# Decoder step: norm, attention, convolution, gated branch merge and feed-forward

A Trainium2 kernel in Tile, and a series of changes to it. Each change is traced through the code, then its result is given.

Weights arrive as units through the wr ring, are split into F32R hi and lo halves, mostly in the wh and wl rings, and are multiplied by three TensorE matmuls per product; `unit` and `ahead` keep a short queue of fetched units. The convolution loop runs projections while `tick` advances the attention generators and the previous convolution, and the results go to the DRAM tile outs. Most gate and feed-forward projections use `seven`, a seven-product block scheme on halved units, with PSUM pairs from pools that are opened and closed around each phase. The branches are then merged under the gates, projected by the U_O units and passed through the feed-forward part. Tile gives slots at first write and generates the semaphores, and from the gate phase on `keep_in_program_order` fixes the order of the matmuls issued through `matmul`.

## The inputs

The reference program's inputs, by name, type and shape:

~~~text
x_prompt: float32 [1, 1024, 1024]
x_sample: float32 [8, 4, 1024]
cache_k_win: float32 [1, 8, 1024, 4, 64]
cache_v_win: float32 [1, 8, 1024, 4, 64]
state_conv: float32 [1, 8, 2, 512]
g_pre_mix: float32 [1, 1024]
g_post_mix: float32 [1, 1024]
g_pre_ffn: float32 [1, 1024]
g_post_ffn: float32 [1, 1024]
w_in: float32 [1, 1024, 6912]
a_ln_g: float32 [1, 512]
a_ln_b: float32 [1, 512]
a_ws: float32 [1, 4, 128, 128]
a_bs: float32 [1, 4, 128]
c_conv_w: float32 [1, 3, 512]
c_conv_b: float32 [1, 512]
w_br_a: float32 [1, 512, 1024]
w_br_b: float32 [1, 256, 1024]
w_br_c: float32 [1, 512, 1024]
b_gate: float32 [1, 3072]
w_o: float32 [1, 1024, 1024]
w_ff_gate: float32 [1, 1024, 2816]
w_ff_up: float32 [1, 1024, 2816]
w_ff_down: float32 [1, 2816, 1024]
~~~

## The kernel

This version passes the check below. Parts that the changes do not touch are left out, as marked.

~~~python
from contextlib import ExitStack, nullcontext
from itertools import chain
import concourse.bass as bass
import concourse.tile as tile
from concourse import mybir
from concourse._compat import with_exitstack
F32 = mybir.dt.float32
F32R = mybir.dt.float32r
AF = mybir.ActivationFunctionType
ALU = mybir.AluOpType
AX = mybir.AxisListType
P = 128
D = 1024
KD = D // P
TP = 1024
TS = 32
T = TP + TS
NB = 3
BW = T // NB
PB = (BW, BW, TP - 2 * BW)
LW = BW
QW = T // 4
QP = 288
H = 64
NKV = 4
AW = 512
FF = 2816
NF = FF // P
DIL = (1, 4, 16)
EPS = 1e-6
NEG = -1.0e30
REFETCH = 4
NKS = 672
SLOPES = [[2.0 ** (-8.0 * (g * NKV + h + 1) / 12.0) * DIL[g] for h in range(NKV)] for g in range(3)]
U_K, U_UA, U_Q, U_C, U_G = 0, 2, 6, 12, 24
U_BA, U_BC, U_BB = 48, 52, 56
U_O, U_FF = 58, 66
N_UNITS = U_FF + 2 * NF
NP = NF // 2
NC = (NP + 1) // 2
def _unit_order():
    n = [(u, False) for u in range(U_G)]
    n[U_UA + 1] = (U_UA + 1, True)
    n += [(u, False) for u in (U_G, U_G + 1, )]
    n += [(U_BA, False), (U_BB, False), (U_BA + 1, False), (U_BA + 2, False), (U_BB + 1, False), (U_BA + 3, False)]
    n += [(u, False) for u in range(U_BC, U_BC + 4)]
    n += [(U_O + f, f >= REFETCH) for f in range(KD)]
    n += [(U_O + f, False) for f in range(REFETCH)] * 3
    return n
@with_exitstack
def tile_decoder_step(ctx: ExitStack, tc: tile.TileContext, i, o):
    nc = tc.nc
    SB, PS = bass.MemoryType.SB, bass.MemoryType.PSUM
    cp = ctx.enter_context(tc.tile_pool(name="cp", bufs=1))
    up = ctx.enter_context(tc.tile_pool(name="up", bufs=32))
    wp = ctx.enter_context(tc.tile_pool(name="wp", bufs=3))
    sp = ctx.enter_context(tc.tile_pool(name="sp", bufs=2))
    front = ExitStack()
    vp = front.enter_context(tc.tile_pool(name="vp", bufs=3))
    banked = ExitStack()
    pp = banked.enter_context(tc.tile_pool(name="pp", bufs=2, space=PS))
    dp = ctx.enter_context(tc.tile_pool(name="dp", bufs=1, space=bass.MemoryType.DRAM))
    serial = [0]
    def nm(s):
        serial[0] += 1
        return f"{s}_{serial[0]}"
    def U(dt=F32, w=T):
        return up.tile([P, w], dt, tag="U", name=nm("U"))
    def V(dt=F32):
        return vp.tile([P, T], dt, tag="V", name=nm("V"))
    banks = {"mm": 2, "s": 4, "t": 1, "o": 1}
    turn = [0]
    def psum(tag=None):
        if tag is None:
            turn[0] += 1
            tag = ("mm", "s", "s")[turn[0] % 3]
        return pp.tile([P, 512], F32, tag=tag, name=nm(tag), bufs=banks[tag])
    def norm_bank():
        return psum("t")
    def const(name, shape, src=None, dt=F32):
        t = cp.tile(shape, dt, tag=name, name=name)
        if src is not None:
            fill(t, src)
        return t
    def small(shape, tag, bufs=2, dt=F32):
        return sp.tile(shape, dt, tag=tag, name=nm(tag), bufs=bufs)
    def tmp(tag="ta"):
        return small([P, 2 * QW], tag, 3)
    def claim(*tiles):
        for t in tiles:
            nc.gpsimd.memset(t[:, :1].bitcast(F32), 0.0)
    def split(x, hi, lo, eng=None):
        nc.scalar.copy(hi, x)
        (eng or nc.vector).tensor_tensor(out=lo, in0=x, in1=hi.bitcast(F32), op=ALU.subtract)
    as_written = [False]
    def matmul(*a, **k):
        ins = nc.tensor.matmul(*a, **k)
        return tc.keep_in_program_order(ins) if as_written[0] else ins
    def mm3(out, w, x, start, stop, onto=False):
        matmul(out, w[0], x[0], start=start, stop=False, skip_group_check=onto)
        matmul(out, w[0], x[1], start=False, stop=False, skip_group_check=onto)
        matmul(out, w[1], x[0], start=False, stop=stop, skip_group_check=onto)
    order = _unit_order()
    ready, fetched, pace = [], [0], [None]
    def load(n):
        raw = wp.tile([P, 1024], F32, tag="wr", name=nm("wr"), bufs=3)
        pace[0] = nc.sync.dma_start(out=raw, in_=i["w"][n])
        return raw
    def fill(out, in_):
        with tc.issue_after(pace[0].ins):
            nc.sync.dma_start(out=out, in_=in_)
    def fetch(n, spare=False, raw=None):
        raw = raw or load(n)
        if spare:
            kept = U_O <= n < U_O + REFETCH + 2
            hi, lo = (V(F32R) if kept else U(F32R))[:, :1024], (V(F32R) if n == U_O + REFETCH else U(F32R))[:, :1024]
        else:
            hi = wp.tile([P, 1024], F32R, tag="wh", name=nm("wh"), bufs=3)
            lo = wp.tile([P, 1024], F32R, tag="wl", name=nm("wl"), bufs=3)
        split(raw, hi, lo)
        return hi, lo
    def ahead(n):
        while len(ready) < n and fetched[0] < len(order):
            m, spare = order[fetched[0]]
            ready.append((m, fetch(m, spare)))
            fetched[0] += 1
    def unit(n, more=1):
        ahead(1 + more)
        m, halves = ready.pop(0)
        assert m == n, (m, n)
        return halves
    def bs(b):
        return slice(b * BW, (b + 1) * BW)
# ... lines 134 to 137 left out
    last = nc.scalar.activation(small([P, 12], "r4")[:, :4], ones[:, :4], AF.Square)
    def rstd(*sums, out=None, soon=True):
        w = sums[0].shape[-1]
        n = w // 32
        ps = norm_bank()
        with tc.high_priority() if soon else nullcontext():
            for q, s in enumerate(sums):
                matmul(ps[:, :w], ones, s, start=q == 0, stop=q == len(sums) - 1)
        t = tmp("tb")[:, :w]
        nc.vector.transpose(t, ps[:, :w])
        r = small([P, 12], "r4")[:, :n]
# ... lines 149 to 158 left out
    G_PM, G_QM, G_PF, G_QF, V_BG, V_CW, V_CB = 0, 8, 16, 24, 32, 56, 68
    def vec(off):
        return vecs[:, off : off + 1]
    h_hi = [U(F32R) for _ in range(KD)]
    h_lo = [U(F32R) for _ in range(KD)]
    def load_blk(src, parts=1, ts=None):
        ts = ts or [U() for _ in range(3)]
        for q in range(3):
            n = min(3, KD - 3 * q)
            step = n if parts == 1 else 1
            for c in range(0, n, step):
                nc.sync.dma_start(
                    out=ts[q][:, c * BW : (c + step) * BW], in_=src[:, 3 * q + c : 3 * q + c + step, :]
                )
        return ts
    def blk(ts, k):
        return ts[k // 3][:, (k % 3) * BW : (k % 3 + 1) * BW]
    def first_sums(xt):
        sums = []
        for q in range(2):
            ssum = small([P, LW], "ssum", 3)[:, :BW]
            for k in range(4 * q, 4 * q + 4):
                sq = ssum if k % 4 == 0 else tmp()[:, :BW]
                nc.scalar.activation(sq, blk(xt, k), AF.Square)
                if k % 4:
                    nc.vector.tensor_add(ssum, ssum, sq)
            sums.append(ssum)
        return sums
    def proj(w, b, ps):
        for k in range(KD):
            c = slice(k * P, (k + 1) * P)
            mm3(
                ps[:, :BW],
                (w[0][:, c], w[1][:, c]),
                (h_hi[k][:, bs(b)], h_lo[k][:, bs(b)]),
                k == 0,
                k == KD - 1,
            )
# ... lines 197 to 200 left out
    def then(f, *args):
        with tc.issue_after(after[0]):
            return f(*args)
    def scale_in(xt, k0, k1):
        for k in range(k0, k1):
            x, hi, lo = blk(xt, k), h_hi[k][:, bs(0)], h_lo[k][:, bs(0)]
            with tc.issue_after(after[0]):
                last = nc.scalar.activation(hi, x, AF.Copy, scale=vec(G_PM + k))
            after[0] = last.ins
            nc.vector.scalar_tensor_tensor(
                out=lo, in0=x, scalar=vec(G_PM + k), in1=hi.bitcast(F32), op0=ALU.mult, op1=ALU.subtract
            )
    def rows_norm(b, xt):
        rstd(*then(first_sums, xt), out=rb[:, bs(b)], soon=False)
    h_dram = dp.tile([P, KD, T], F32, tag="h_dram", name="h_dram")
    def normed(b, xt):
        for k in range(KD):
            x = blk(xt, k)
            nc.vector.scalar_tensor_tensor(
                out=x, in0=x, scalar=vec(G_PM + k), in1=rb[:, bs(b)], op0=ALU.mult, op1=ALU.mult
            )
            split(x, h_hi[k][:, bs(b)], h_lo[k][:, bs(b)])
# ... lines 223 to 230 left out
    raw = [wp.tile([P, 1024], F32, tag="wr", name=nm("wr"), bufs=3)]
# ... lines 232 to 237 left out
    w4 = [[wp.tile([P, 1024], F32R, tag=t, name=nm(t), bufs=3) for t in ("wh", "wl")]]
# ... lines 239 to 270 left out
    HV = (AW + 256) // 2
    def wv_half(c):
        wv = []
        for k2 in range(KD // 2):
            raw = wp.tile([P, 1024], F32, tag="wr", name=nm("wr"), bufs=3)
            nc.sync.dma_start(out=raw[:, : 2 * HV], in_=i["wv"][c, k2])
            hi, lo = U(F32R), U(F32R)
            split(raw[:, : 2 * HV], hi[:, : 2 * HV], lo[:, : 2 * HV])
            for q in range(2):
                wv.append((hi[:, q * HV : (q + 1) * HV], lo[:, q * HV : (q + 1) * HV]))
        return wv
    hs = wp.tile([P, 1024], F32R, tag="wh", name=nm("wh"), bufs=3)
# ... lines 283 to 289 left out
    v_dram = dp.tile([TP, 256], F32, tag="v_dram", name="v_dram")
    v_smp = const("v_smp", [TS, 256])
    gv = [U(F32, 1024) for _ in range(5)]
    def gvt(n):
        return gv[n // 2][:, (n % 2) * AW : (n % 2 + 1) * AW]
    mv = const("mv", [P, 9, 2])
    nc.vector.memset(mv, 1.0)
    def va_stats(n, rows):
        st = small([P, 6], "bst")
        nc.vector.bn_stats(out=st[:rows], in_=gvt(n)[:rows])
        nc.vector.bn_aggr(out=mv[:rows, n, :], in_=st[:rows])
# ... lines 301 to 389 left out
    outs = dp.tile([10, P, T], F32, tag="outs", name="outs")
# ... lines 391 to 415 left out
    st_dram = dp.tile([TP, 3, 8], F32, tag="st_dram", name="st_dram")
    oT = [[None, None] for _ in range(3)]
    def regroup(dst, ps, g, b):
        d, n0, n = DIL[g], b * BW, PB[b]
        nc.vector.tensor_scalar(
            out=dst[:, :TP].rearrange("p (c a) -> p c a", c=d)[:, :, n0 // d : (n0 + n) // d],
            in0=ps[:, :n].rearrange("p (a c) -> p c a", c=d),
            scalar1=H ** -0.5,
            scalar2=None,
            op0=ALU.mult,
        )
# ... lines 427 to 574 left out
    def sample_set(se):
# ... lines 576 to 583 left out
        for _ in range(3):
            yield
        pa, pb = psum("s"), psum("s")
        rows = [slice(32 * j, 32 * j + 32) for j in range(4)]
        qb = [qs[:, hp, bg * 4 + j, :] for j in range(4)]
        for j, r in enumerate(rows):
            nc.tensor.matmul(
                pa[r, :512], qb[j], kv[j // 2][:, (j % 2) * 512 : (j % 2 + 1) * 512], start=True, stop=True
            )
        for j, r in enumerate(rows):
            nc.tensor.matmul(pb[r, :P], qb[j], kv[2][:, j * P : (j + 1) * P], start=True, stop=True)
        for j, r in enumerate(rows):
            nc.tensor.matmul(pb[r, P : P + TS], qb[j], kS[:, hp, :], start=True, stop=True)
        s = msk
        m0 = small([P, 1], "m0")
        m = stS[:, 0, se : se + 1]
        nc.vector.tensor_tensor_reduce(
            out=s[:, :512], in0=pa, in1=msk[:, :512], scale=1.0, scalar=-3.0e38,
            op0=ALU.add, op1=ALU.max, accum_out=m0,
        )
        nc.vector.tensor_tensor_reduce(
            out=s[:, 512:NKS], in0=pb[:, :160], in1=msk[:, 512:NKS], scale=1.0, scalar=m0,
            op0=ALU.add, op1=ALU.max, accum_out=m,
        )
        nm_ = small([P, 1], "nms")
        nc.vector.tensor_scalar(out=nm_, in0=m, scalar1=-1.0, scalar2=None, op0=ALU.mult)
        nc.scalar.activation(
            s[:, :NKS], s[:, :NKS], AF.Exp, bias=nm_, accum_out=stS[:, 1, se : se + 1]
        )
        yield
        pT = U()
        tp = psum("t")
        for c in range(4):
            nc.tensor.transpose(tp[:, c * P : (c + 1) * P], s[:, c * P : (c + 1) * P], ident)
        nc.vector.tensor_copy(pT[:, :512], tp)
        tp = psum("t")
        nc.tensor.transpose(tp[:, :P], s[:, 512:640], ident)
        nc.tensor.transpose(tp[:TS, P : 2 * P], s[:, 640:NKS], ident)
        nc.vector.tensor_copy(pT[:, 512:640], tp[:, :P])
        nc.vector.tensor_copy(pT[:TS, 640:768], tp[:TS, P : 2 * P])
        yield
        po = psum("o")
        for c in range(5):
            for j, r in enumerate(rows):
                m = j * 5 + c + 4
                vc = kv[2 + m // 8][:, (m % 8) * P : (m % 8 + 1) * P]
                nc.tensor.matmul(
                    po[r, :P], pT[:, c * P + 32 * j : c * P + 32 * j + 32], vc,
                    start=c == 0, stop=False,
                )
        for j, r in enumerate(rows):
            nc.tensor.matmul(
                po[r, :P], pT[:TS, 640 + 32 * j : 640 + 32 * j + 32], v_smp[:, hp * P : (hp + 1) * P],
                start=False, stop=True,
            )
        nc.scalar.copy(oS[:, se, :], po[:, :P])
        yield
    def branch_in(o0, nk, xs):
        ts = [U() for _ in range(nk)]
        for k, t in enumerate(ts):
            fill(t, outs[o0 + k])
        for t in ts:
            yield
            xs.append((U(F32R), U(F32R)))
            split(t, *xs[-1])
    def mix_groups():
# ... lines 650 to 666 left out
        for g in range(3):
            dst = den if g == 0 else dtmp
            nc.vector.tensor_tensor(out=dst, in0=rw[:, :, g * 4 : g * 4 + 4], in1=dn[g], op=ALU.mult)
            if g:
                nc.vector.tensor_add(den, den, dtmp)
        nc.vector.reciprocal(den, den)
        for g in range(3):
            s = rw[:, :, g * 4 : g * 4 + 4]
            nc.vector.tensor_tensor(out=s, in0=s, in1=den, op=ALU.mult)
        yield
        yield
        rT = U(F32R, TP)[:12], U(F32R, TP)[:12]
        for half in range(2):
            tp = psum("t")
            for n in range(4):
                nc.tensor.transpose(tp[:12, n * P : (n + 1) * P], rw[:, half * 4 + n, :], ident)
# ... lines 683 to 686 left out
        for hp in range(2):
            for g in range(3):
                for half in range(2):
                    ps = psum("s")
                    for q in range(2):
                        nc.tensor.matmul(
# ... lines 693 to 703 left out
                    if g == 0:
                        nc.vector.tensor_tensor(out=dst, in0=ps, in1=oT[0][hp][:, half * 512 : (half + 1) * 512], op=ALU.mult)
                    else:
                        t5 = tmp("tb")[:, :512]
                        nc.vector.tensor_tensor(
                            out=t5.rearrange("p (a c) -> p a c", c=d), in0=psv, in1=src, op=ALU.mult
                        )
                        nc.vector.tensor_add(dst, dst, t5)
                yield
            nc.scalar.dma_start(out=outs[4 + hp][:, :TP], in_=ob[hp][:, :TP])
    def sample_sum():
        tp = psum("t")
        nc.tensor.transpose(tp[:4, :P], stS[:, 0, :], ident)
        nc.tensor.transpose(tp[:4, P : 2 * P], stS[:, 1, :], ident)
        sT = tmp()[:4, : 2 * P]
        nc.vector.tensor_copy(sT, tp[:4, : 2 * P])
        mv4 = sT[:, :P].rearrange("p (j g x) -> p j g x", j=4, x=8)
        dv4 = sT[:, P:].rearrange("p (j g x) -> p j g x", j=4, x=8)
        yield
        mxs = small([4, 4, 8], "mxs", 1)
        nc.vector.tensor_tensor(out=mxs, in0=mv4[:, :, 0, :], in1=mv4[:, :, 1, :], op=ALU.max)
        nc.vector.tensor_tensor(out=mxs, in0=mxs, in1=mv4[:, :, 2, :], op=ALU.max)
        ws = tmp()[:4, :P]
        nc.vector.memset(ws, 0.0)
        wv4 = ws.rearrange("p (j g x) -> p j g x", j=4, x=8)
        for g in range(3):
            nc.vector.tensor_tensor(out=wv4[:, :, g, :], in0=mv4[:, :, g, :], in1=mxs, op=ALU.subtract)
        nc.scalar.activation(ws, ws, AF.Exp)
        dsum = small([4, 4, 8], "dsum", 1)
        dt2 = small([4, 4, 8], "dt2", 1)
        for g in range(3):
            dst = dsum if g == 0 else dt2
            nc.vector.tensor_tensor(out=dst, in0=wv4[:, :, g, :], in1=dv4[:, :, g, :], op=ALU.mult)
            if g:
                nc.vector.tensor_add(dsum, dsum, dt2)
        nc.vector.reciprocal(dsum, dsum)
        for g in range(3):
            nc.vector.tensor_tensor(out=wv4[:, :, g, :], in0=wv4[:, :, g, :], in1=dsum, op=ALU.mult)
        yield
        tp = psum("t")
        nc.tensor.transpose(tp[:, :4], ws, ident[:4, :4])
        rS = small([P, 4], "rS", 1)
        nc.vector.tensor_copy(rS, tp[:, :4])
        for hp in range(2):
            yield
            ps = psum("t")
            for bg in range(2):
                se = hp * 2 + bg
                nc.vector.scalar_tensor_tensor(
                    out=oS[:, se, :], in0=oS[:, se, :], scalar=rS[:, se : se + 1], in1=hmask, op0=ALU.mult, op1=ALU.mult
                )
                nc.tensor.matmul(ps[:, bg * 16 : bg * 16 + 16], oS[:, se, :], selS, start=True, stop=True)
            obs = small([P, TS], "obs")
            nc.scalar.copy(obs, ps[:, :TS])
            nc.scalar.dma_start(out=outs[4 + hp][:, TP:], in_=obs)
    cst = const("cst", [P, 4, 8, 2], i["cst"])
    convo = const("convo", [P, 4, 18])
    def conv(f, z, yb):
        zs = small([P, 8, 6], "zs")
        nc.vector.tensor_copy(zs[:, :, 0:2], cst[:, f])
        nc.vector.tensor_copy(zs[:, :, 2:6], z[:, TP:].rearrange("p (b t) -> p b t", t=4))
        nc.vector.tensor_copy(convo[:, f, 0:2], z[:, TP - 2 : TP])
        nc.vector.tensor_copy(convo[:, f, 2:18].rearrange("p (b t) -> p b t", t=2), zs[:, :, 4:6])
        yield
        y = V()
        cw = [vec(V_CW + 3 * f + t) for t in range(3)]
        cb_ = vec(V_CB + f)
        nc.vector.tensor_scalar(
            out=y[:, :TP], in0=z[:, :TP], scalar1=cw[2], scalar2=cb_, op0=ALU.mult, op1=ALU.add
        )
        ys = y[:, TP:].rearrange("p (b t) -> p b t", t=4)
        nc.vector.tensor_scalar(
            out=ys, in0=zs[:, :, 2:6], scalar1=cw[2], scalar2=cb_, op0=ALU.mult, op1=ALU.add
        )
        for s in (1, 2):
            nc.vector.scalar_tensor_tensor(
                out=y[:, s:TP], in0=z[:, : TP - s], scalar=cw[2 - s], in1=y[:, s:TP], op0=ALU.mult, op1=ALU.add
            )
            nc.vector.scalar_tensor_tensor(
                out=ys, in0=zs[:, :, 2 - s : 6 - s], scalar=cw[2 - s], in1=ys, op0=ALU.mult, op1=ALU.add
            )
            yield
        nc.vector.tensor_mul(y, y, yb)
        nc.scalar.dma_start(out=outs[6 + f], in_=y)
        if f == 3:
            nc.scalar.dma_start(out=o["conv"], in_=convo)
        yield
    attn = chain(mix_groups(), *(sample_set(se) for se in range(4)), sample_sum())
    taps = iter(())
    def tick():
        next(taps, None)
        next(attn, None)
    sets = [[None] * 8, [None] * 8]
    def qs_(q):
        return slice(q * QW, (q + 1) * QW)
    def put(n, x, s):
        hi, lo = U(F32R), U(F32R)
        split(x, hi, lo)
        sets[s][n] = [(hi[:, qs_(k)], lo[:, qs_(k)]) for k in range(4)]
    def halves(s, b11, b21, b12, b22):
        def sub(out, a, b):
            nc.vector.tensor_tensor(out=out, in0=a, in1=b, op=ALU.subtract)
        sub(b12, b12, b11)
        sub(b22, b22, b12)
        yield
        sub(b11, b22, b11)
        sub(b21, b21, b22)
        put(2, b22, s)
        yield
        put(3, b11, s)
        put(4, b12, s)
        yield
        put(5, b21, s)
        yield
    turns, wx = {"wr": 0, "wh": 0, "wl": 0}, None
    def ring(tag, dt=F32R):
        turns[tag] += wx is not None
        if turns[tag] % 4 == 1:
            return wx.tile([P, 1024], dt, tag=tag + "x", name=nm(tag), bufs=1)
        return wp.tile([P, 1024], dt, tag=tag, name=nm(tag), bufs=3)
    def pair():
        return pf.tile([P, 1024], F32, tag="pair", name=nm("pair"), bufs=4)
    def raw_unit(n):
        t = ring("wr", F32)
        pace[0] = nc.sync.dma_start(out=t, in_=i["w"][n])
        return t
    def halved(n0, n1, spare):
        r0, r1 = raw_unit(n0), raw_unit(n1)
        a, b = slice(0, 512), slice(512, 1024)
        out = {}
        def parts(n, x, tiles, c):
            hi, lo = tiles[0][:, c], tiles[1][:, c]
            split(x, hi, lo)
            out[n] = hi, lo
        def total(out, x, y, op):
            nc.vector.tensor_tensor(out=out, in0=x, in1=y, op=op)
        t = ring("wh"), ring("wl")
        parts(0, r0[:, a], t, a)
        s1 = tmp("tb")[:, :512]
        total(s1, r1[:, a], r1[:, b], ALU.add)
        total(r1[:, a], r0[:, a], r1[:, a], ALU.subtract)
        total(r0[:, a], s1, r0[:, a], ALU.subtract)
        parts(2, r0[:, a], t, b)
        t = ring("wh"), ring("wl")
        parts(1, r0[:, b], t, a)
        parts(3, r1[:, a], t, b)
        total(r0[:, b], r0[:, b], r0[:, a], ALU.subtract)
        h1 = spare(F32R)
        split(s1, h1[:, a], h1[:, b])
        out[4] = h1[:, a], h1[:, b]
        t = ring("wh"), ring("wl")
        parts(5, r1[:, b], t, a)
        parts(6, r0[:, b], t, b)
        return out
    def banks_for(ss):
        return psum() if len(ss) == 1 else pair()
    def product(ps, w, n, ss, start=True):
        for e, s in enumerate(ss):
            out = ps[:, e * 512 : e * 512 + QW]
            for k in range(4):
                c = slice(k * P, (k + 1) * P)
                mm3(out, (w[n][0][:, c], w[n][1][:, c]), sets[s][n][k], start and k == 0, k == 3, onto=not start)
    def by_set(x, ss):
        return x.rearrange("p (s h t) -> p s h t", s=2, h=2)[:, ss[0] : ss[0] + len(ss)]
    beside = [iter(())]
    def seven(w, ss, c11, c22, c21, c12):
        n = len(ss)
        def view(ps):
            return ps.rearrange("p (s t) -> p s t", s=n)[:, :, :QW]
        def e(tag):
            return tmp(tag).rearrange("p (s t) -> p s t", s=2)[:, :n]
        def add(out, ps, y):
            nc.vector.tensor_tensor(out=out, in0=view(ps), in1=y, op=ALU.add)
        p1, u2, u3 = e("ta"), e("tb"), e("ta")
        A, B = banks_for(ss), banks_for(ss)
        product(A, w, 0, ss)
        nc.scalar.copy(p1, view(A))
        next(beside[0], None)
        product(B, w, 2, ss)
        add(u2, B, p1)
        next(beside[0], None)
        product(A, w, 1, ss, start=False)
        c11(view(A))
        next(beside[0], None)
        C, E = banks_for(ss), banks_for(ss)
        product(C, w, 3, ss)
        add(u3, C, u2)
        product(E, w, 4, ss)
        t22 = c22(None)
        t22 = e("tb") if t22 is None else t22
        add(t22, E, u3)
        c22(t22)
        product(C, w, 5, ss, start=False)
        c21(view(C), u2)
        product(E, w, 6, ss, start=False)
        c12(view(E), u2, t22)
    def left(gen):
        for _ in gen:
            pass
    def quarters(s):
        ts = []
        for q in (2 * s, 2 * s + 1):
            for c in range(2):
                t = (V if q == 2 and c else U)()
                fill(t.rearrange("p (f t) -> p f t", f=4), h_dram[:, 4 * c : 4 * c + 4, qs_(q)])
                ts.append(t)
        return ts
    others = iter(())
    for f in range(4):
        z, yb = U(), U()
        for q, dst in enumerate((z, yb)):
            w = unit(U_C + 3 * f + q)
            for b in range(NB):
                ps = psum("mm")
                proj(w, b, ps)
                nc.scalar.copy(dst[:, bs(b)], ps[:, :BW])
                tick()
                if f == 3:
                    next(others, None)
        w = unit(U_C + 3 * f + 2)
        for b in range(NB):
            ps = psum("mm")
            proj(w, b, ps)
            nc.vector.tensor_tensor(out=z[:, bs(b)], in0=ps[:, :BW], in1=z[:, bs(b)], op=ALU.mult)
            tick()
        left(taps)
        taps = conv(f, z, yb)
        if f == 2:
            left(attn)
            others = halves(0, *quarters(0))
    left(others)
    sig_dram = dp.tile([24, P, T], F32, tag="sig_dram", name="sig_dram")
    def bias_of(u):
        return vec(V_BG + (u if u < 8 else u + 8 if u < 16 else u - 8))
    def sigmoid(out, ps, u):
        nc.scalar.activation(out, ps, AF.Sigmoid, bias=bias_of(u))
    for s in range(2):
        even, odd = qs_(2 * s), qs_(2 * s + 1)
        sets[s][0] = [(h_hi[k][:, even], h_lo[k][:, even]) for k in range(4)]
        sets[s][1] = [(h_hi[k][:, even], h_lo[k][:, even]) for k in range(4, KD)]
        sets[s][6] = [(h_hi[k][:, odd], h_lo[k][:, odd]) for k in range(4, KD)]
    as_written[0] = True
    for u in range(2):
        sig, w = V(), unit(U_G + u)
        for b in range(NB):
            ps = psum()
            proj(w, b, ps)
            sigmoid(sig[:, bs(b)], ps[:, :BW], u)
            if u == 0 and b == 0:
                left(taps)
                others = halves(1, *quarters(1))
            next(others, None)
        nc.scalar.dma_start(out=sig_dram[u], in_=sig)
    left(others)
    banked.close()
    mid = ExitStack()
    pf = mid.enter_context(tc.tile_pool(name="pf0", bufs=4, space=PS, reuse_waits="tile"))
    def gates(w, u, ss, a0, a1):
        v0, v1 = by_set(a0, ss), by_set(a1, ss)
        def add(out, ps, u2, u):
            nc.vector.tensor_tensor(out=out, in0=ps, in1=u2, op=ALU.add)
            sigmoid(out, out, u)
        def c22(t):
            if t is not None:
                sigmoid(t, t, u + 1)
            return v1[:, :, 1]
        seven(
            w, ss, lambda ps: sigmoid(v0[:, :, 0], ps, u), c22,
            lambda ps, u2: add(v1[:, :, 0], ps, u2, u + 1),
            lambda ps, u2, t: add(v0[:, :, 1], ps, u2, u),
        )
    for u in range(2, 24, 2):
        w = halved(U_G + u, U_G + u + 1, V)
        a0, a1 = V(), V()
        gates(w, u, (0, 1), a0, a1)
        nc.scalar.dma_start(out=sig_dram[u], in_=a0)
        nc.scalar.dma_start(out=sig_dram[u + 1], in_=a1)
    mid.close()
    banked = ExitStack()
    pp = banked.enter_context(tc.tile_pool(name="pp1", bufs=2, space=PS, reuse_waits="tile"))
    mg = []
    def gated(u):
        sig = V()
        fill(sig, sig_dram[u])
        return sig
    def merge(j, ts, sig, w, xs, first=False):
        ps = psum()[:, : ts.stop - ts.start]
        nk = len(xs)
        for k in range(nk):
            c = ((j % (KD // nk)) * nk + k) * P
            mm3(
                ps, (w[0][:, c : c + P], w[1][:, c : c + P]), (xs[k][0][:, ts], xs[k][1][:, ts]),
                k == 0, k == nk - 1,
            )
        dst, s = mg[j][:, ts], sig[:, ts]
        nc.vector.tensor_tensor(out=dst if first else s, in0=ps, in1=s, op=ALU.mult)
        if not first:
            nc.vector.tensor_add(dst, dst, s)
    xs_a, xs_b, xs_c = [], [], []
    coming = chain(branch_in(0, 4, xs_a), branch_in(4, 2, xs_b), branch_in(6, 4, xs_c))
    for _ in range(7):
        next(coming)
    for j in range(KD):
        sig_a, sig_b = gated(j), gated(16 + j)
        if j % 2 == 0:
            wa = unit(U_BA + j // 2)
        if j % 4 == 0:
            wb = unit(U_BB + j // 4)
        mg.append(U())
        for b in range(NB):
            merge(j, bs(b), sig_a, wa, xs_a, True)
        for b in range(NB):
            merge(j, bs(b), sig_b, wb, xs_b)
        next(coming, None)
    left(coming)
    def qblk(ts, k):
        return ts[k // 4][:, (k % 4) * QW : (k % 4 + 1) * QW]
    mx_hi, mx_lo = ([[U(F32R), U(F32R)] for _ in range(4)] for _ in range(2))
    for j in range(KD):
        sig = gated(8 + j)
        if j % 2 == 0:
            wbr = unit(U_BC + j // 2)
        if j < KD - 1:
            for b in range(NB):
                merge(j, bs(b), sig, wbr, xs_c)
        for q in range(4):
            if j == KD - 1:
                merge(j, qs_(q), sig, wbr, xs_c)
            split(mg[j][:, qs_(q)], qblk(mx_hi[q], j), qblk(mx_lo[q], j))
    x1_dram = dp.tile([P, KD, T], F32, tag="x1_dram", name="x1_dram")
    mixes, held, squares = [None] * 4, [], [None]
    def wo_mm(q, f0, f1):
        if f0 == 0:
            mixes[q] = [U(), U()], [U(), U()], tmp("tb")
            first = qblk(mixes[q - 1][0] if q else mx_hi[0], 0)[:, :1].bitcast(F32)
            for t in (*mixes[q][0], *mixes[q][1]):
                nc.scalar.copy(t[:, :1], first)
            for c in range(2):
                nc.sync.dma_start(out=mixes[q][1][c], in_=i["xQ"][q, c])
        mix, _, ssum = mixes[q]
        for f in range(f0, f1):
            if q == 0 or f < REFETCH:
                w = unit(U_O + f)
                if f >= REFETCH:
                    held.append(w)
            else:
                w = held[f - REFETCH]
            ps = psum()[:, :QW]
            for k in range(KD):
                c = slice(k * P, (k + 1) * P)
                mm3(ps, (w[0][:, c], w[1][:, c]), (qblk(mx_hi[q], k), qblk(mx_lo[q], k)), k == 0, k == KD - 1)
            nc.scalar.activation(qblk(mix, f), ps, AF.Copy, scale=vec(G_QM + f))
            if f % 2 == 0:
                squares[0] = tmp() if f else ssum
            sq = squares[0]
            nc.scalar.activation(sq[:, f % 2 * QW : (f % 2 + 1) * QW], ps, AF.Square)
            if f % 2 and f > 1:
                nc.vector.tensor_add(ssum, ssum, sq)
    def folded(s):
        nc.vector.tensor_add(s[:, :QW], s[:, :QW], s[:, QW:])
        return s[:, :QP]
    def by_token(x, r):
        v = x.rearrange("p (f t) -> p f t", f=4)
        nc.vector.tensor_tensor(out=v, in0=v, in1=r[:, :QW].unsqueeze(1).to_broadcast([P, 4, QW]), op=ALU.mult)
    def wo_norm(q):
        mix, x, ssum = mixes[q]
# ... lines 1070 to 1072 left out
        for c in range(2):
            by_token(mix[c], r)
            nc.vector.tensor_add(mix[c], mix[c], x[c])
            for h in range(2):
                sq = tmp() if s2 else tmp("tb")
                nc.scalar.activation(sq, mix[c][:, 2 * h * QW : 2 * (h + 1) * QW], AF.Square)
                if s2:
# ... lines 1080 to 1091 left out
        for c in range(2):
            v = x[c].rearrange("p (f t) -> p f t", f=4)
            nc.vector.tensor_tensor(
                out=v, in0=mix[c].rearrange("p (f t) -> p f t", f=4),
                in1=r[:, :QW].unsqueeze(1).to_broadcast([P, 4, QW]), op=ALU.mult,
            )
            for f in range(4 * c, 4 * c + 4):
# ... lines 1099 to 1101 left out
    def part(*gens):
        for g in gens:
            if next(g, 1) is None:
                return
    t_dram = dp.tile([7, NC, P, T], F32, tag="t_dram", name="t_dram")
    def gate_up(f, w, ss, a):
        av = by_set(a, ss)
        def up(ps, u2):
            t = tmp("ta").rearrange("p (s t) -> p s t", s=2)[:, : len(ss)]
            nc.vector.tensor_tensor(out=t, in0=ps, in1=u2, op=ALU.add)
            nc.vector.tensor_tensor(out=av[:, :, 0], in0=t, in1=av[:, :, 0], op=ALU.mult)
        def gate(ps, u2, t22):
            nc.vector.tensor_tensor(out=av[:, :, 1], in0=ps, in1=u2, op=ALU.add)
            nc.scalar.activation(av[:, :, 1], av[:, :, 1], AF.Silu)
            nc.vector.tensor_tensor(out=av[:, :, 1], in0=t22, in1=av[:, :, 1], op=ALU.mult)
        seven(w, ss, lambda ps: nc.scalar.activation(av[:, :, 0], ps, AF.Silu), lambda t: None, up, gate)
    def spill(f, a):
        p, v = f // 2, by_set(a, (0, 1))
        def out(n, x):
            at = t_dram[n, p // 2, :, p % 2 * 2 * QW : (p % 2 + 1) * 2 * QW]
            nc.scalar.dma_start(out=at.rearrange("p (s t) -> p s t", s=2), in_=x)
        def sub(n, x, y, z):
            nc.vector.tensor_tensor(out=x, in0=y, in1=z, op=ALU.subtract)
            out(n, x)
        if f % 2 == 0:
            out(0, v[:, :, 0])
            evens.append(v)
            return iter(())
        out(6, v[:, :, 1])
        out(1, v[:, :, 0])
        b11, b12, b21, b22 = *(evens[p][:, :, h] for h in range(2)), *(v[:, :, h] for h in range(2))
        def parts():
            sub(4, b12, b12, b11)
            sub(2, b22, b22, b12)
            yield
            sub(3, b11, b22, b11)
            sub(5, b21, b21, b22)
            yield
        return parts()
    evens = []
    DIRECT = 2
    todo = []
    def tock():
        for g in todo:
            if next(g, 1) is None:
                return
    for q in range(4):
# ... lines 1149 to 1155 left out
    def as_is(f):
        r = raw_unit(U_FF + f)
        hi = V(F32R)[:, :1024] if f > 1 else ring("wh")
        lo = V(F32R)[:, :1024] if f == 3 else ring("wl")
        split(r, hi, lo)
        return hi, lo
    def quarter(w, q, a):
        for half in range(2):
            ps = psum()[:, :QW]
            for k in range(KD):
                c = slice(k * P, (k + 1) * P)
                x = sets[q // 2][((0, 1), (7, 6))[q % 2][k // 4]][k % 4]
                mm3(ps, (w[half][0][:, c], w[half][1][:, c]), x, k == 0, k == KD - 1)
            if half:
                nc.vector.tensor_tensor(out=a[:, qs_(q)], in0=ps, in1=a[:, qs_(q)], op=ALU.mult)
            else:
                nc.scalar.activation(a[:, qs_(q)], ps, AF.Silu)
            tock()
    firsts = []
    todo.append(halves(0, *mixes[0][1], *mixes[1][1]))
    for f in range(DIRECT):
        w = as_is(2 * f), as_is(2 * f + 1)
# ... lines 1178 to 1181 left out
    for g in todo:
        for _ in g:
            pass
    todo = [halves(1, *mixes[2][1], *mixes[3][1])]
    w = halved(U_FF + 2 * DIRECT, U_FF + 2 * DIRECT + 1, U)
    for f, (v, a) in enumerate(firsts):
        quarter(v, 3, a)
# ... lines 1189 to 1192 left out
    gate_up(DIRECT, w, (0,), a)
    left(beside[0])
    gate_up(DIRECT, w, (1,), a)
    beside[0] = spill(DIRECT, a)
    front.close()
    banked.close()
    wx = ctx.enter_context(tc.tile_pool(name="wx", bufs=1, reuse_waits="tile"))
    mid = ExitStack()
    pf = mid.enter_context(tc.tile_pool(name="pf", bufs=4, space=PS, reuse_waits="tile"))
    s1_dram = dp.tile([NC, P, 1024], F32, tag="s1_dram", name="s1_dram")
    ORDER = (0, 1, 2, 3, 5, 4, 6)
    steps = [(n, c) for n in ORDER for c in range(NC)]
    a11, a12 = [None] * NC, [None] * NC
    def tiles_of(c):
        return min(2, NP - 2 * c)
    def coming_in(n, c):
        nk = tiles_of(c)
        t = U()
        nc.sync.dma_start(out=t[:, : nk * 2 * QW], in_=t_dram[n, c, :, : nk * 2 * QW])
        rs = []
        for src in {0: (0,), 1: (1,), 2: (2, 3), 3: (2,), 5: (3,), 4: (-1,), 6: ()}[n]:
            r = U() if n < 2 else ring("wr", F32)
            r = r[:, : nk * 512]
            nc.sync.dma_start(out=r, in_=(i["wd"][src] if src >= 0 else s1_dram)[c, :, : nk * 512])
            rs.append(r)
        return t[:, : nk * 2 * QW], rs
    def operands(n, c, t, rs):
        def total(out, x, y, op):
            nc.vector.tensor_tensor(out=out, in0=x, in1=y, op=op)
# ... lines 1222 to 1246 left out
    loads, made = {}, {}
    def prepare(m, ahead=4, ready=3):
        for e in range(m, min(m + ahead, len(steps))):
            if e not in loads:
                loads[e] = coming_in(*steps[e])
        for e in range(m, min(m + ready + (m > len(steps) - 5), len(steps))):
            if e not in made:
                made[e] = operands(*steps[e], *loads[e])
    def starting():
        prepare(0, 2, 0)
        yield
        prepare(0, 3, 1)
        yield
# ... lines 1260 to 1269 left out
    pd = ctx.enter_context(tc.tile_pool(name="pd", bufs=1, space=PS, reuse_waits="tile"))
    def bank(j):
        return pd.tile([P, 512], F32, tag=f"bank{j}", name=nm("bank"), bufs=1)
    def onto_bank(j, n, c, ops):
        w, x = ops
        nk = tiles_of(c)
        fresh = n in (0, 2, 3, 4)
        for k in range(nk):
            cw = slice(k * 512 + j % 4 * P, k * 512 + (j % 4 + 1) * P)
            cx = slice(k * 2 * QW + j // 4 * QW, k * 2 * QW + (j // 4 + 1) * QW)
            mm3(
                banks8[j][:, :QW], (w[0][:, cw], w[1][:, cw]), (x[0][:, cx], x[1][:, cx]),
                fresh and c == 0 and k == 0, c == NC - 1 and k == nk - 1, onto=not fresh,
            )
    acc = [[None, None] for _ in range(4)]
    def part_of(q, c, f):
        if acc[q][c] is None:
            acc[q][c] = U()
        return acc[q][c][:, f * QW : (f + 1) * QW]
    def taken(j, n):
        s, f = j // 4, j % 4
        ps, u = banks8[j][:, :QW], part_of(2 * s + 1, 0, f)
        if n < 2:
            nc.scalar.copy(u if n == 0 else part_of(2 * s, 0, f), ps)
            return
        out = {2: u, 6: u, 5: part_of(2 * s, 1, f)}.get(n)
        if out is None:
            out = part_of(2 * s + 1, 1, f)
        nc.vector.tensor_tensor(out=out, in0=ps, in1=out if n in (2, 4, 6) else u, op=ALU.add)
# ... lines 1299 to 1361 left out
_OUTS = {
# ... lines 1363 to 1422 left out
def cache_positions():
    return list(range(512, TP)) + [16 * m + r for r in range(4) for m in range(32)]
# ... lines 1425 to 1427 left out
    def cols(w, c0, n=P):
        k = w.shape[0] // P
        return w[:, c0 : c0 + n].reshape(k, P, n).transpose(1, 0, 2).reshape(P, k * n)
# ... lines 1431 to 1448 left out
    def fvec(v):
        return v.reshape(-1, P).T
# ... lines 1451 to 1478 left out
def kernel(**inputs):
# ... lines 1480 to 1486 left out
    for n, v in given.items():
        v = np.ascontiguousarray(v)
        arrays[f"in_{n}"] = v
        ins[n] = nc.dram_tensor(f"in_{n}", v.shape, mybir.dt.from_np(v.dtype), kind="ExternalInput").ap()
    for n, s in _OUTS.items():
        outs[n] = nc.dram_tensor(f"out_{n}", s, F32, kind="ExternalOutput").ap()
# ... lines 1493 to 1512 left out
~~~

## The check

Each version is built for the chip and then run in the instruction-level simulator with its race detector on. The run must end, and the outputs must be finite and agree with the reference within bounds. A version can fail by a data race (a PSUM bank conflict among them), a semaphore race, a deadlock, NaN or inf, wrong values, a read of memory that it has not written, or a refusal by the build. The simulator fills memory that was never written with NaN and refuses most reads of bytes that still belong to an earlier tile. Tile gives a tile its slot at its first write; tiles of one tag take their slots in the order in which the code first writes them, while other ready work may be reordered; a deadlock over slots is found when the kernel is built.

## Change 1, to the kernel above

~~~diff
--- before.py
+++ after.py
@@ -39,7 +39,7 @@
 NP = NF // 2
 NC = (NP + 1) // 2
 def _unit_order():
-    n = [(u, False) for u in range(U_G)]
+    n = [(u, False) for u in range(U_C + 6)]
     n[U_UA + 1] = (U_UA + 1, True)
     n += [(u, False) for u in (U_G, U_G + 1, )]
     n += [(U_BA, False), (U_BB, False), (U_BA + 1, False), (U_BA + 2, False), (U_BB + 1, False), (U_BA + 3, False)]
@@ -758,14 +758,14 @@
             nc.scalar.dma_start(out=outs[4 + hp][:, TP:], in_=obs)
     cst = const("cst", [P, 4, 8, 2], i["cst"])
     convo = const("convo", [P, 4, 18])
-    def conv(f, z, yb):
+    def conv(f, z, yb, room):
         zs = small([P, 8, 6], "zs")
         nc.vector.tensor_copy(zs[:, :, 0:2], cst[:, f])
         nc.vector.tensor_copy(zs[:, :, 2:6], z[:, TP:].rearrange("p (b t) -> p b t", t=4))
         nc.vector.tensor_copy(convo[:, f, 0:2], z[:, TP - 2 : TP])
         nc.vector.tensor_copy(convo[:, f, 2:18].rearrange("p (b t) -> p b t", t=2), zs[:, :, 4:6])
         yield
-        y = V()
+        y = room()
         cw = [vec(V_CW + 3 * f + t) for t in range(3)]
         cb_ = vec(V_CB + f)
         nc.vector.tensor_scalar(
@@ -792,6 +792,7 @@
     taps = iter(())
     def tick():
         next(taps, None)
+        next(attn, None)
         next(attn, None)
     sets = [[None] * 8, [None] * 8]
     def qs_(q):
@@ -855,8 +856,9 @@
         parts(5, r1[:, b], t, a)
         parts(6, r0[:, b], t, b)
         return out
+    paired = [False]
     def banks_for(ss):
-        return psum() if len(ss) == 1 else pair()
+        return psum() if len(ss) == 1 and not paired[0] else pair()
     def product(ps, w, n, ss, start=True):
         for e, s in enumerate(ss):
             out = ps[:, e * 512 : e * 512 + QW]
@@ -908,8 +910,9 @@
                 fill(t.rearrange("p (f t) -> p f t", f=4), h_dram[:, 4 * c : 4 * c + 4, qs_(q)])
                 ts.append(t)
         return ts
-    others = iter(())
-    for f in range(4):
+    def second():
+        yield from halves(1, *quarters(1))
+    for f in range(2):
         z, yb = U(), U()
         for q, dst in enumerate((z, yb)):
             w = unit(U_C + 3 * f + q)
@@ -918,8 +921,6 @@
                 proj(w, b, ps)
                 nc.scalar.copy(dst[:, bs(b)], ps[:, :BW])
                 tick()
-                if f == 3:
-                    next(others, None)
         w = unit(U_C + 3 * f + 2)
         for b in range(NB):
             ps = psum("mm")
@@ -927,11 +928,9 @@
             nc.vector.tensor_tensor(out=z[:, bs(b)], in0=ps[:, :BW], in1=z[:, bs(b)], op=ALU.mult)
             tick()
         left(taps)
-        taps = conv(f, z, yb)
-        if f == 2:
-            left(attn)
-            others = halves(0, *quarters(0))
-    left(others)
+        taps = conv(f, z, yb, V)
+    left(attn)
+    others = chain(halves(0, *quarters(0)), second())
     sig_dram = dp.tile([24, P, T], F32, tag="sig_dram", name="sig_dram")
     def bias_of(u):
         return vec(V_BG + (u if u < 8 else u + 8 if u < 16 else u - 8))
@@ -949,11 +948,12 @@
             ps = psum()
             proj(w, b, ps)
             sigmoid(sig[:, bs(b)], ps[:, :BW], u)
-            if u == 0 and b == 0:
-                left(taps)
-                others = halves(1, *quarters(1))
+            next(taps, None)
             next(others, None)
+            if b:
+                next(others, None)
         nc.scalar.dma_start(out=sig_dram[u], in_=sig)
+    left(taps)
     left(others)
     banked.close()
     mid = ExitStack()
@@ -972,6 +972,44 @@
             lambda ps, u2: add(v1[:, :, 0], ps, u2, u + 1),
             lambda ps, u2, t: add(v0[:, :, 1], ps, u2, u),
         )
+    conv_dram = dp.tile([4, P, T], F32, tag="conv_dram", name="conv_dram")
+    def plain(w, ss, a0, a1):
+        v0, v1 = by_set(a0, ss), by_set(a1, ss)
+        def add(out, ps, u2):
+            nc.vector.tensor_tensor(out=out, in0=ps, in1=u2, op=ALU.add)
+        seven(
+            w, ss, lambda ps: nc.scalar.copy(v0[:, :, 0], ps), lambda t: v1[:, :, 1],
+            lambda ps, u2: add(v1[:, :, 0], ps, u2),
+            lambda ps, u2, t: add(v0[:, :, 1], ps, u2),
+        )
+    def times(w, ss, a0, a1):
+        v0, v1 = by_set(a0, ss), by_set(a1, ss)
+        def mult(out, x):
+            nc.vector.tensor_tensor(out=out, in0=x, in1=out, op=ALU.mult)
+        def added(out, ps, u2):
+            t = tmp("ta").rearrange("p (s t) -> p s t", s=2)[:, : len(ss)]
+            nc.vector.tensor_tensor(out=t, in0=ps, in1=u2, op=ALU.add)
+            mult(out, t)
+        def c12(ps, u2, t22):
+            added(v0[:, :, 1], ps, u2)
+            mult(v1[:, :, 1], t22)
+        seven(
+            w, ss, lambda ps: mult(v0[:, :, 0], ps), lambda t: None,
+            lambda ps, u2: added(v1[:, :, 0], ps, u2), c12,
+        )
+    z = V(), V()
+    w = halved(U_C + 6, U_C + 9, V)
+    paired[0] = True
+    for s in range(2):
+        plain(w, (s,), *z)
+    paired[0] = False
+    times(halved(U_C + 8, U_C + 11, V), (0, 1), *z)
+    yb = V(), V()
+    for k in range(2):
+        nc.scalar.dma_start(out=conv_dram[k], in_=z[k])
+    plain(halved(U_C + 7, U_C + 10, V), (0, 1), *yb)
+    for k in range(2):
+        nc.scalar.dma_start(out=conv_dram[2 + k], in_=yb[k])
     for u in range(2, 24, 2):
         w = halved(U_G + u, U_G + u + 1, V)
         a0, a1 = V(), V()
@@ -1000,7 +1038,16 @@
         if not first:
             nc.vector.tensor_add(dst, dst, s)
     xs_a, xs_b, xs_c = [], [], []
-    coming = chain(branch_in(0, 4, xs_a), branch_in(4, 2, xs_b), branch_in(6, 4, xs_c))
+    coming = chain(
+        branch_in(0, 4, xs_a), branch_in(4, 2, xs_b), branch_in(6, 2, xs_c), iter((None,) * 3), branch_in(8, 2, xs_c)
+    )
+    def conv_late(k):
+        z, yb = U(), U()
+        fill(z, conv_dram[k])
+        fill(yb, conv_dram[2 + k])
+        yield
+        yield from conv(2 + k, z, yb, U)
+    taps = chain(conv_late(0), conv_late(1))
     for _ in range(7):
         next(coming)
     for j in range(KD):
@@ -1012,8 +1059,11 @@
         mg.append(U())
         for b in range(NB):
             merge(j, bs(b), sig_a, wa, xs_a, True)
+            next(taps, None)
         for b in range(NB):
             merge(j, bs(b), sig_b, wb, xs_b)
+        if j == 3:
+            left(taps)
         next(coming, None)
     left(coming)
     def qblk(ts, k):
~~~

The third and fourth convolution groups' projections move from the unit loop into seven-product passes under pf0, parked in conv_dram and convolved during the branch merges. Two things are to be checked: whether the three wh and wl slots hold w for both plain calls beside the halves unit(U_G + 1) fetches ahead, and whether outs[8] and outs[9] are written before branch_in(8, 2, xs_c) reads them.

At `u == 1`, `unit(U_G + u)` has `more=1`, so `ahead(2)` also fetches U_BA, the entry after U_G + 1. Its split fills one of the three wh and one of the three wl slots, and its reader is `merge`, after all the pf0 work. `halved(U_C + 6, U_C + 9, V)` wants three wh/wl pairs: parts 0/2, 1/3 and 5/6. Two slots remain, and the first two pairs take them.

Both of those pairs are last read by the second `plain` call. `as_written[0]` is True, so its matmuls follow `product(C, w, 5, ss, start=False)` of the first call, which reads the 5/6 pair. That pair waits for a slot, the slot for the second call, the second call for the first, and the first for that pair. r0 and r1 still owe parts 5 and 6 and keep two wr slots; U_C + 8 fills the third, and the load of U_C + 11 waits as well.

Both outs writes are issued by `j == 3`, before `branch_in(8, 2, xs_c)` starts at `j == 4`, so that place holds. The slot circle deadlocks the build.

Verdict: it deadlocks.

Result: the version deadlocked.

~~~text
DeadlockException: Deadlock detected!
Tile wr_706_4523 (needed by I-4524, InstDMACopy from kernel.py::829) is waiting for a slot of tag 'wr' of pool 'wp' (bufs=3); all of that tag's slots are held by wr_681_4295, wr_682_4297, wr_705_4521.
Tile wh_689_4319 (needed by I-4321, InstTensorCopy from kernel.py::93) is waiting for a slot of tag 'wh' of pool 'wp' (bufs=3); all of that tag's slots are held by wh_666_4185, wh_683_4299, wh_686_4309.
If the tiles on a line above must be live at the same time, raise bufs= for their tag or give some of them another tag.
  line 1543, in kernel: with tile.TileContext(nc) as tc:
~~~

## Change 2, to the kernel above

~~~diff
--- before.py
+++ after.py
@@ -39,7 +39,7 @@
 NP = NF // 2
 NC = (NP + 1) // 2
 def _unit_order():
-    n = [(u, False) for u in range(U_G)]
+    n = [(u, False) for u in range(U_C + 6)]
     n[U_UA + 1] = (U_UA + 1, True)
     n += [(u, False) for u in (U_G, U_G + 1, )]
     n += [(U_BA, False), (U_BB, False), (U_BA + 1, False), (U_BA + 2, False), (U_BB + 1, False), (U_BA + 3, False)]
@@ -758,14 +758,14 @@
             nc.scalar.dma_start(out=outs[4 + hp][:, TP:], in_=obs)
     cst = const("cst", [P, 4, 8, 2], i["cst"])
     convo = const("convo", [P, 4, 18])
-    def conv(f, z, yb):
+    def conv(f, z, yb, room):
         zs = small([P, 8, 6], "zs")
         nc.vector.tensor_copy(zs[:, :, 0:2], cst[:, f])
         nc.vector.tensor_copy(zs[:, :, 2:6], z[:, TP:].rearrange("p (b t) -> p b t", t=4))
         nc.vector.tensor_copy(convo[:, f, 0:2], z[:, TP - 2 : TP])
         nc.vector.tensor_copy(convo[:, f, 2:18].rearrange("p (b t) -> p b t", t=2), zs[:, :, 4:6])
         yield
-        y = V()
+        y = room()
         cw = [vec(V_CW + 3 * f + t) for t in range(3)]
         cb_ = vec(V_CB + f)
         nc.vector.tensor_scalar(
@@ -792,6 +792,7 @@
     taps = iter(())
     def tick():
         next(taps, None)
+        next(attn, None)
         next(attn, None)
     sets = [[None] * 8, [None] * 8]
     def qs_(q):
@@ -855,8 +856,9 @@
         parts(5, r1[:, b], t, a)
         parts(6, r0[:, b], t, b)
         return out
+    paired = [False]
     def banks_for(ss):
-        return psum() if len(ss) == 1 else pair()
+        return psum() if len(ss) == 1 and not paired[0] else pair()
     def product(ps, w, n, ss, start=True):
         for e, s in enumerate(ss):
             out = ps[:, e * 512 : e * 512 + QW]
@@ -908,8 +910,9 @@
                 fill(t.rearrange("p (f t) -> p f t", f=4), h_dram[:, 4 * c : 4 * c + 4, qs_(q)])
                 ts.append(t)
         return ts
-    others = iter(())
-    for f in range(4):
+    def second():
+        yield from halves(1, *quarters(1))
+    for f in range(2):
         z, yb = U(), U()
         for q, dst in enumerate((z, yb)):
             w = unit(U_C + 3 * f + q)
@@ -918,8 +921,6 @@
                 proj(w, b, ps)
                 nc.scalar.copy(dst[:, bs(b)], ps[:, :BW])
                 tick()
-                if f == 3:
-                    next(others, None)
         w = unit(U_C + 3 * f + 2)
         for b in range(NB):
             ps = psum("mm")
@@ -927,11 +928,9 @@
             nc.vector.tensor_tensor(out=z[:, bs(b)], in0=ps[:, :BW], in1=z[:, bs(b)], op=ALU.mult)
             tick()
         left(taps)
-        taps = conv(f, z, yb)
-        if f == 2:
-            left(attn)
-            others = halves(0, *quarters(0))
-    left(others)
+        taps = conv(f, z, yb, V)
+    left(attn)
+    others = chain(halves(0, *quarters(0)), second())
     sig_dram = dp.tile([24, P, T], F32, tag="sig_dram", name="sig_dram")
     def bias_of(u):
         return vec(V_BG + (u if u < 8 else u + 8 if u < 16 else u - 8))
@@ -944,16 +943,17 @@
         sets[s][6] = [(h_hi[k][:, odd], h_lo[k][:, odd]) for k in range(4, KD)]
     as_written[0] = True
     for u in range(2):
-        sig, w = V(), unit(U_G + u)
+        sig, w = V(), unit(U_G + u, 1 - u)
         for b in range(NB):
             ps = psum()
             proj(w, b, ps)
             sigmoid(sig[:, bs(b)], ps[:, :BW], u)
-            if u == 0 and b == 0:
-                left(taps)
-                others = halves(1, *quarters(1))
+            left(taps)
             next(others, None)
+            if b:
+                next(others, None)
         nc.scalar.dma_start(out=sig_dram[u], in_=sig)
+    left(taps)
     left(others)
     banked.close()
     mid = ExitStack()
@@ -972,6 +972,45 @@
             lambda ps, u2: add(v1[:, :, 0], ps, u2, u + 1),
             lambda ps, u2, t: add(v0[:, :, 1], ps, u2, u),
         )
+    conv_dram = dp.tile([4, P, T], F32, tag="conv_dram", name="conv_dram")
+    def plain(w, ss, a0, a1):
+        v0, v1 = by_set(a0, ss), by_set(a1, ss)
+        def add(out, ps, u2):
+            nc.vector.tensor_tensor(out=out, in0=ps, in1=u2, op=ALU.add)
+        seven(
+            w, ss, lambda ps: nc.scalar.copy(v0[:, :, 0], ps), lambda t: v1[:, :, 1],
+            lambda ps, u2: add(v1[:, :, 0], ps, u2),
+            lambda ps, u2, t: add(v0[:, :, 1], ps, u2),
+        )
+    def times(w, ss, a0, a1):
+        v0, v1 = by_set(a0, ss), by_set(a1, ss)
+        def mult(out, x):
+            nc.vector.tensor_tensor(out=out, in0=x, in1=out, op=ALU.mult)
+        def added(out, ps, u2):
+            t = tmp("ta").rearrange("p (s t) -> p s t", s=2)[:, : len(ss)]
+            nc.vector.tensor_tensor(out=t, in0=ps, in1=u2, op=ALU.add)
+            mult(out, t)
+        def c12(ps, u2, t22):
+            added(v0[:, :, 1], ps, u2)
+            mult(v1[:, :, 1], t22)
+        seven(
+            w, ss, lambda ps: mult(v0[:, :, 0], ps), lambda t: None,
+            lambda ps, u2: added(v1[:, :, 0], ps, u2), c12,
+        )
+    z = V(), V()
+    w = halved(U_C + 6, U_C + 9, V)
+    paired[0] = True
+    for s in range(2):
+        plain(w, (s,), *z)
+    paired[0] = False
+    ahead(1)
+    times(halved(U_C + 8, U_C + 11, V), (0, 1), *z)
+    yb = V(), V()
+    for k in range(2):
+        nc.scalar.dma_start(out=conv_dram[k], in_=z[k])
+    plain(halved(U_C + 7, U_C + 10, V), (0, 1), *yb)
+    for k in range(2):
+        nc.scalar.dma_start(out=conv_dram[2 + k], in_=yb[k])
     for u in range(2, 24, 2):
         w = halved(U_G + u, U_G + u + 1, V)
         a0, a1 = V(), V()
@@ -1000,7 +1039,16 @@
         if not first:
             nc.vector.tensor_add(dst, dst, s)
     xs_a, xs_b, xs_c = [], [], []
-    coming = chain(branch_in(0, 4, xs_a), branch_in(4, 2, xs_b), branch_in(6, 4, xs_c))
+    coming = chain(
+        branch_in(0, 4, xs_a), branch_in(4, 2, xs_b), branch_in(6, 2, xs_c), iter((None,) * 3), branch_in(8, 2, xs_c)
+    )
+    def conv_late(k):
+        z, yb = U(), U()
+        fill(z, conv_dram[k])
+        fill(yb, conv_dram[2 + k])
+        yield
+        yield from conv(2 + k, z, yb, U)
+    taps = chain(conv_late(0), conv_late(1))
     for _ in range(7):
         next(coming)
     for j in range(KD):
@@ -1012,8 +1060,11 @@
         mg.append(U())
         for b in range(NB):
             merge(j, bs(b), sig_a, wa, xs_a, True)
+            next(taps, None)
         for b in range(NB):
             merge(j, bs(b), sig_b, wb, xs_b)
+        if j == 3:
+            left(taps)
         next(coming, None)
     left(coming)
     def qblk(ts, k):
~~~

Two of four convolution groups move to seven-product passes under pf0, their results going through conv_dram, and the U_BA prefetch moves to ahead(1) after the plain calls. Two things are to be checked: whether the wh and wl slots that w needs come free before the second plain call, and whether conv_late writes outs[8] and outs[9] before branch_in(8, 2, xs_c) reads them.

`unit(U_G + u, 1 - u)` passes `more=0` at `u == 1`; ready already holds U_G + 1, so `ahead(1)` fetches nothing. The three wh and wl slots then belong to units whose matmuls precede the `plain` calls. Pairs 0/2, 1/3 and 5/6 of w take all three and stay for both calls. `ahead(1)` stands after the second call, so U_BA takes the 0/2 slot once that call's product 2 is done. The next `halved` uses the other two slots, and its 5/6 pair takes the slot of its own 0/2 pair, which the single `times` call frees after product 2 and before product 5. Every slot is freed by earlier matmuls.

Each `j` advances taps three times. The write of outs[8] falls on the fifth step, at `j == 1`, and that of outs[9] on the tenth, at `j == 3`. `coming` yields 4 + 2 + 2 + 3 = 11 times before `branch_in(8, 2, xs_c)`; seven steps precede the loop, so its fills are issued at `j == 4`. Both writes come first, and Tile's dependency on outs orders the reads after them.

Verdict: it passes the check.

Result: the version passed the check.

## Change 3, on top of change 2

~~~diff
--- before.py
+++ after.py
@@ -765,7 +765,7 @@
         nc.vector.tensor_copy(convo[:, f, 0:2], z[:, TP - 2 : TP])
         nc.vector.tensor_copy(convo[:, f, 2:18].rearrange("p (b t) -> p b t", t=2), zs[:, :, 4:6])
         yield
-        y = room()
+        y = V()
         cw = [vec(V_CW + 3 * f + t) for t in range(3)]
         cb_ = vec(V_CB + f)
         nc.vector.tensor_scalar(
@@ -792,7 +792,6 @@
     taps = iter(())
     def tick():
         next(taps, None)
-        next(attn, None)
         next(attn, None)
     sets = [[None] * 8, [None] * 8]
     def qs_(q):
@@ -943,12 +942,12 @@
         sets[s][6] = [(h_hi[k][:, odd], h_lo[k][:, odd]) for k in range(4, KD)]
     as_written[0] = True
     for u in range(2):
-        sig, w = V(), unit(U_G + u, 1 - u)
+        sig, w = V(), unit(U_G + u)
         for b in range(NB):
             ps = psum()
             proj(w, b, ps)
             sigmoid(sig[:, bs(b)], ps[:, :BW], u)
-            left(taps)
+            next(taps, None)
             next(others, None)
             if b:
                 next(others, None)
@@ -1003,7 +1002,6 @@
     for s in range(2):
         plain(w, (s,), *z)
     paired[0] = False
-    ahead(1)
     times(halved(U_C + 8, U_C + 11, V), (0, 1), *z)
     yb = V(), V()
     for k in range(2):
~~~

The convolution always takes y from V, tick advances attn once, taps advance stepwise in the gate loop, and unit(U_G + u) regains its default lookahead while ahead(1) goes. Two things are to be checked: whether the wh and wl slots suffice for both plain calls on w beside the halves fetched ahead, and whether the three V slots serve y along with sig_a and sig_b.

At `u == 1`, `unit(U_G + u)` uses `more=1`, so `ahead(2)` fetches U_BA behind U_G + 1. U_BA's halves occupy one wh and one wl slot of three until `merge`. `halved(U_C + 6, U_C + 9, V)` splits parts 0/2 and 1/3 into the remaining two slots of each tag, and `parts(5, r1[:, b], t, a)` opens a third pair.

The `s == 0` call needs that third pair at `product(C, w, 5, ss, start=False)`. The first two pairs are released only by the `s == 1` call, whose matmuls `keep_in_program_order` places after it, and U_BA's slot only by merges later still. Four tiles are wanted for three slots, and none of the three is freed before the fourth is written and read. r0 and r1 are pinned by the pending parts 5 and 6, so with U_C + 8 loaded the wr ring is full and the load of U_C + 11 waits.

In the merge loop `sig_a` and `sig_b` take two V slots and one y the third; the merges of a pass free both gates for the next `j`. That place holds, but the wh and wl circle comes earlier, and the build deadlocks.

Verdict: it deadlocks.

Result: the version deadlocked.

~~~text
DeadlockException: Deadlock detected!
Tile wr_706_4523 (needed by I-4524, InstDMACopy from kernel.py::828) is waiting for a slot of tag 'wr' of pool 'wp' (bufs=3); all of that tag's slots are held by wr_681_4295, wr_682_4297, wr_705_4521.
Tile wh_689_4319 (needed by I-4321, InstTensorCopy from kernel.py::93) is waiting for a slot of tag 'wh' of pool 'wp' (bufs=3); all of that tag's slots are held by wh_666_4185, wh_683_4299, wh_686_4309.
If the tiles on a line above must be live at the same time, raise bufs= for their tag or give some of them another tag.
  line 1542, in kernel: with tile.TileContext(nc) as tc:
~~~

## Change 4, on top of change 2

~~~diff
--- before.py
+++ after.py
@@ -765,7 +765,7 @@
         nc.vector.tensor_copy(convo[:, f, 0:2], z[:, TP - 2 : TP])
         nc.vector.tensor_copy(convo[:, f, 2:18].rearrange("p (b t) -> p b t", t=2), zs[:, :, 4:6])
         yield
-        y = room()
+        y = V()
         cw = [vec(V_CW + 3 * f + t) for t in range(3)]
         cb_ = vec(V_CB + f)
         nc.vector.tensor_scalar(
@@ -792,7 +792,6 @@
     taps = iter(())
     def tick():
         next(taps, None)
-        next(attn, None)
         next(attn, None)
     sets = [[None] * 8, [None] * 8]
     def qs_(q):
~~~

Every convolution now takes y from the V ring instead of the room argument, and tick advances attn one step rather than two. Two things are to be checked: whether the three V slots serve conv_late's y beside sig_a and sig_b in the merge loop without a circular wait, and whether left(attn) can finish the remaining steps while conv(1, ...) still holds z and yb.

Each `j` first fills sig_a and sig_b, two V slots. y of conv(2) is first written on the third step of taps, at `j == 0`, in the third slot, and leaves for outs[8] on the fifth, at `j == 1`. y of conv(3) is first written on the eighth step, at `j == 2`. The gates of the next `j` take the slots that the merges above them in the code release. So one y and two gates are held at a time, and each slot is freed by earlier work.

After the `f == 1` pass, conv(0) has ended and `taps = conv(f, z, yb, V)` only creates a generator. h_hi and h_lo hold sixteen U slots, z and yb two. Eighteen ticks cover steps 1 to 18, in the order of the kernel above for `f` 0 and 1. Steps 19 to 36, issued by ticks 10 to 18 in the version it starts from, move into `left(attn)`. Those ticks had z of this pass beside yb or conv(0)'s tiles, never fewer than two slots. `left(attn)` has exactly two beside each step, so no step needs more room.

Verdict: it passes the check.

Result: the version passed the check.

## Change 5, on top of change 2

~~~diff
--- before.py
+++ after.py
@@ -1003,7 +1003,6 @@
     for s in range(2):
         plain(w, (s,), *z)
     paired[0] = False
-    ahead(1)
     times(halved(U_C + 8, U_C + 11, V), (0, 1), *z)
     yb = V(), V()
     for k in range(2):
~~~

The ahead(1) call between the plain calls and times goes, so U_BA is first fetched by unit in the merge loop. Two things are to be checked: whether the wr, wh and wl slots for U_BA and U_BB come free from the last halved before merge needs them, and whether ready still yields units in the order that unit asserts.

The last `halved` takes units U_G + 22 and U_G + 23. Its r0 and r1 end with the splits of parts 5 and 6, and its three wh/wl pairs end with products 2, 3 and 6 of the `gates` call that follows. Those matmuls precede every merge in program order and read nothing from a merge. At `j == 0`, `unit(U_BA)` runs `ahead(2)` and loads U_BA and U_BB, and `unit(U_BB)` then loads U_BA + 1: three tiles for three slots in each of wr, wh and wl. U_BA + 2 is fetched at `j == 2` and takes the slot that U_BA leaves after the merges of `j == 1`. Each slot is released by work ahead of its next writer.

`unit(U_G + 1, 0)` pops the only entry, so ready is empty after the two-unit loop, and `halved` loads through `raw_unit` without touching ready or fetched. The order continues U_BA, U_BB, U_BA + 1, U_BA + 2, U_BB + 1, U_BA + 3, U_BC. The loop asks for U_BA units at even `j`, for U_BB units after them at `j` 0 and 4, and the next loop over `j` asks for the U_BC units. Every `assert m == n` is met.

Verdict: it passes the check.

Result: the version passed the check.

## Change 6, on top of change 5

~~~diff
--- before.py
+++ after.py
@@ -948,7 +948,7 @@
             ps = psum()
             proj(w, b, ps)
             sigmoid(sig[:, bs(b)], ps[:, :BW], u)
-            left(taps)
+            next(taps, None)
             next(others, None)
             if b:
                 next(others, None)
~~~

In the two-unit gate loop, the pending convolution advances one step per block instead of being drained at the first block. Two things are to be checked: whether the three V slots cover sig, y and the V tile of quarters(1) in their first-write order, and whether z and yb release their U slots before the put calls of halves(1, ...) need them.

At `u == 0`, sig is first written in block 0, y on conv(1)'s second step in block 1, and the V tile of quarters(1), its `q == 2`, `c == 1` tile, in block 2, where the fifth step of others enters `second()`. These are the three V slots. The sig of `u == 1` is the fourth first write and takes the slot of the first sig, which leaves through the DMA to sig_dram[0]. That DMA needs only the three finished sigmoids, so no wait turns back on itself.

conv(1) reads z last on its third step, in block 2 of `u == 0`, and yb last in `nc.vector.tensor_mul(y, y, yb)` on its fourth, in block 0 of `u == 1`. In that block `next(taps, None)` stands before `next(others, None)`, which issues `put(2, b22, s)` of halves(1). h_hi and h_lo hold 16 U slots and the puts of set 0 hold 8. The three U quarters are each released after their own put, so puts 2 to 5 need 29, 30, 31 and 32 slots. The ring has 32, and z and yb are already out.

Verdict: it passes the check.

Result: the version passed the check.
